# Starting the first expert-gather block during the tail of the first routing stage, and letting each gather window open before the previous one has fully drained

A Trainium2 kernel in raw Bass, reviewed for correctness before it was run.

## The reference

~~~python
import jax
import jax.numpy as jnp
from jax import lax
import numpy as np
D_MODEL = 1024
BATCH = 1
SEQ = 512
DEPTH = 2
N_A_LAYERS = DEPTH // 2
N_B_LAYERS = DEPTH - N_A_LAYERS
EPS = 1e-6
GLA_HEADS = 4
GLA_DK = D_MODEL // 2
GLA_DV = D_MODEL
GLA_HK = GLA_DK // GLA_HEADS
GLA_HV = GLA_DV // GLA_HEADS
GLA_GATE_RANK = 16
GLA_GATE_NORM = 16.0
GLA_CHUNK = 64
GLA_IN = 2 * GLA_DK + 2 * GLA_DV + GLA_GATE_RANK
FOX_HD = 64
FOX_HEADS = D_MODEL // FOX_HD
FOX_QBLOCK = 128
FOX_FGATE_BIAS = 2.0
PEER_HEADS = 8
PEER_NKEYS = 128
PEER_EXPERTS = PEER_NKEYS * PEER_NKEYS
PEER_TOPK = 16
PEER_DQ = 256
PEER_TOKBLOCK = 128
kernel_name = "yoco_gla_fox_peer_adaln"
F32 = jnp.float32
def _rms(x):
    x32 = x.astype(F32)
    return x32 * lax.rsqrt(jnp.mean(x32 * x32, axis=-1, keepdims=True) + EPS)
def rmsnorm_gain(x, g):
    return (_rms(x) * g.astype(F32)).astype(x.dtype)
def adaln(x, shift, scale):
    y = _rms(x) * (1.0 + scale[:, None, :].astype(F32)) + shift[:, None, :].astype(F32)
    return y.astype(x.dtype)
def gla_mixer(h, w_in, w_gate2, b_gate, o_norm, w_out):
    B, S, _ = h.shape
    C, H = GLA_CHUNK, GLA_HEADS
    nc = S // C
    proj = h @ w_in
    q, k, v, g, glow = jnp.split(
        proj, [GLA_DK, 2 * GLA_DK, 2 * GLA_DK + GLA_DV, 2 * GLA_DK + 2 * GLA_DV], axis=-1)
    gk = jax.nn.log_sigmoid((glow @ w_gate2 + b_gate).astype(F32)) / GLA_GATE_NORM
    def heads(t, hd):
        return t.reshape(B, nc, C, H, hd).transpose(1, 0, 3, 2, 4)
    qc = heads(q * (GLA_HK ** -0.5), GLA_HK)
    kc = heads(k, GLA_HK)
    vc = heads(v, GLA_HV)
    gc = heads(gk, GLA_HK)
    causal = jnp.tril(jnp.ones((C, C), dtype=bool))
    def step(state, inp):
        qb, kb, vb, gb = inp
        b = jnp.cumsum(gb, axis=-2)
        qf = qb.astype(F32)
        kf = kb.astype(F32)
        vf = vb.astype(F32)
        o_inter = jnp.einsum('bhtk,bhkv->bhtv', qf * jnp.exp(b), state)
        rel = jnp.where(causal[:, :, None], b[..., :, None, :] - b[..., None, :, :], -jnp.inf)
        attn = jnp.einsum('bhtk,bhsk,bhtsk->bhts', qf, kf, jnp.exp(rel))
        o = o_inter + jnp.einsum('bhts,bhsv->bhtv', attn, vf)
        b_last = b[..., -1:, :]
        state = (jnp.exp(b[..., -1, :])[..., None] * state
                 + jnp.einsum('bhsk,bhsv->bhkv', kf * jnp.exp(b_last - b), vf))
        return state, o.astype(vb.dtype)
    state0 = jnp.zeros((B, H, GLA_HK, GLA_HV), F32)
    _, o = lax.scan(step, state0, (qc, kc, vc, gc))
    o = o.transpose(1, 0, 3, 2, 4).reshape(B, S, H, GLA_HV)
    o = rmsnorm_gain(o, o_norm) * jax.nn.silu(g.reshape(B, S, H, GLA_HV))
    return o.reshape(B, S, GLA_DV) @ w_out
def fox_shared_kv(hk, w_kvf, b_f, k_norm):
    B, S, _ = hk.shape
    proj = hk @ w_kvf
    k, v, f = jnp.split(proj, [D_MODEL, 2 * D_MODEL], axis=-1)
    k = rmsnorm_gain(k.reshape(B, S, FOX_HEADS, FOX_HD), k_norm).transpose(0, 2, 1, 3)
    v = v.reshape(B, S, FOX_HEADS, FOX_HD).transpose(0, 2, 1, 3)
    log_f = jax.nn.log_sigmoid(f.astype(F32) + b_f.astype(F32))
    cum = jnp.cumsum(log_f, axis=1).transpose(0, 2, 1)
    return k, v, cum
def fox_mixer(h, k, v, cum, w_qg, q_norm, w_out):
    B, S, _ = h.shape
    QB = FOX_QBLOCK
    q, g = jnp.split(h @ w_qg, [D_MODEL], axis=-1)
    q = rmsnorm_gain(q.reshape(B, S, FOX_HEADS, FOX_HD), q_norm).transpose(0, 2, 1, 3)
    scale = FOX_HD ** -0.5
    diag = jnp.tril(jnp.ones((QB, QB), dtype=bool))
    outs = []
    for i in range(S // QB):
        lo, hi = i * QB, (i + 1) * QB
        s = jnp.einsum('bhqd,bhkd->bhqk', q[:, :, lo:hi], k[:, :, :hi]).astype(F32) * scale
        s = s + cum[:, :, lo:hi, None] - cum[:, :, None, :hi]
        mask = jnp.concatenate([jnp.ones((QB, lo), dtype=bool), diag], axis=1)
        p = jax.nn.softmax(jnp.where(mask, s, -jnp.inf), axis=-1)
        outs.append(jnp.einsum('bhqk,bhkd->bhqd', p.astype(v.dtype), v[:, :, :hi]))
    o = jnp.concatenate(outs, axis=2).transpose(0, 2, 1, 3).reshape(B, S, D_MODEL)
    o = o * jax.nn.sigmoid(g)
    return o @ w_out
def peer_ffn(h, w_q, sub_keys, u_tab, v_tab):
    B, S, D = h.shape
    TB, K, NK, PH = PEER_TOKBLOCK, PEER_TOPK, PEER_NKEYS, PEER_HEADS
    xt = h.reshape((B * S) // TB, TB, D)
    def block(xb):
        q = (xb @ w_q).reshape(TB, PH, 2, PEER_DQ // 2)
        s = jnp.einsum('thpd,hpnd->thpn', q, sub_keys).astype(F32)
        s_half, i_half = lax.top_k(s, K)
        cand = (s_half[:, :, 0, :, None] + s_half[:, :, 1, None, :]).reshape(TB, PH, K * K)
        top_s, top_c = lax.top_k(cand, K)
        i0 = jnp.take_along_axis(i_half[:, :, 0], top_c // K, axis=-1)
        i1 = jnp.take_along_axis(i_half[:, :, 1], top_c % K, axis=-1)
        idx = i0 * NK + i1
        gate = jax.nn.softmax(top_s, axis=-1)
        a = jax.nn.gelu(jnp.einsum('td,thkd->thk', xb, u_tab[idx]).astype(F32), approximate=False)
        w = (gate * a).astype(xb.dtype)
        return jnp.einsum('thk,thkd->td', w, v_tab[idx])
    return lax.map(block, xt).reshape(B, S, D)
def setup_inputs(seed: int = 0) -> dict:
    key = jax.random.key(seed)
    ks = jax.random.split(key, 21)
    def nrm(k, shape, scale):
        return jax.random.normal(k, shape, F32) * scale
    NA, NB, D = N_A_LAYERS, N_B_LAYERS, D_MODEL
    return {
        'x': nrm(ks[0], (BATCH, SEQ, D), 1.0),
        'c': nrm(ks[1], (BATCH, D), 1.0),
        'mod_w': nrm(ks[2], (DEPTH, D, 6 * D), 0.5 * D ** -0.5),
        'mod_b': nrm(ks[3], (DEPTH, 6 * D), 0.02),
        'gla_w_in': nrm(ks[4], (NA, D, GLA_IN), D ** -0.5),
        'gla_w_gate2': nrm(ks[5], (NA, GLA_GATE_RANK, GLA_DK), GLA_GATE_RANK ** -0.5),
        'gla_b_gate': nrm(ks[6], (NA, GLA_DK), 0.02),
        'gla_o_norm': 1.0 + nrm(ks[7], (NA, GLA_HV), 0.02),
        'gla_w_out': nrm(ks[8], (NA, GLA_DV, D), GLA_DV ** -0.5),
        'kv_mod_w': nrm(ks[9], (D, 2 * D), 0.5 * D ** -0.5),
        'kv_mod_b': nrm(ks[10], (2 * D,), 0.02),
        'fox_w_kvf': nrm(ks[11], (D, 2 * D + FOX_HEADS), D ** -0.5),
        'fox_b_f': FOX_FGATE_BIAS + nrm(ks[12], (FOX_HEADS,), 0.1),
        'fox_k_norm': 1.0 + nrm(ks[13], (FOX_HD,), 0.02),
        'fox_w_qg': nrm(ks[14], (NB, D, 2 * D), D ** -0.5),
        'fox_q_norm': 1.0 + nrm(ks[15], (NB, FOX_HD), 0.02),
        'fox_w_out': nrm(ks[16], (NB, D, D), D ** -0.5),
        'peer_w_q': nrm(ks[17], (DEPTH, D, PEER_HEADS * PEER_DQ), D ** -0.5),
        'peer_sub_keys': nrm(ks[18], (DEPTH, PEER_HEADS, 2, PEER_NKEYS, PEER_DQ // 2), (PEER_DQ // 2) ** -0.5),
        'peer_u': nrm(ks[19], (DEPTH, PEER_EXPERTS, D), D ** -0.5),
        'peer_v': nrm(ks[20], (DEPTH, PEER_EXPERTS, D), PEER_HEADS ** -0.5),
    }
def reference(x, c, mod_w, mod_b, gla_w_in, gla_w_gate2, gla_b_gate, gla_o_norm, gla_w_out,
              kv_mod_w, kv_mod_b, fox_w_kvf, fox_b_f, fox_k_norm, fox_w_qg, fox_q_norm, fox_w_out,
              peer_w_q, peer_sub_keys, peer_u, peer_v):
    shared = None
    for layer in range(DEPTH):
        if layer == N_A_LAYERS:
            kv_shift, kv_scale = jnp.split(c @ kv_mod_w + kv_mod_b, 2, axis=-1)
            shared = fox_shared_kv(adaln(x, kv_shift, kv_scale), fox_w_kvf, fox_b_f, fox_k_norm)
        mod = c @ mod_w[layer] + mod_b[layer]
        sh1, sc1, g1, sh2, sc2, g2 = jnp.split(mod, 6, axis=-1)
        h = adaln(x, sh1, sc1)
        if layer < N_A_LAYERS:
            mix = gla_mixer(h, gla_w_in[layer], gla_w_gate2[layer], gla_b_gate[layer],
                            gla_o_norm[layer], gla_w_out[layer])
        else:
            j = layer - N_A_LAYERS
            k_sh, v_sh, cum_sh = shared
            mix = fox_mixer(h, k_sh, v_sh, cum_sh, fox_w_qg[j], fox_q_norm[j], fox_w_out[j])
        x = x + g1[:, None, :] * mix
        h = adaln(x, sh2, sc2)
        x = x + g2[:, None, :] * peer_ffn(h, peer_w_q[layer], peer_sub_keys[layer],
                                          peer_u[layer], peer_v[layer])
    return x
_drawn_inputs = setup_inputs
def setup_inputs(seed=0):
    import zlib
    import numpy as np
    out = dict(_drawn_inputs(seed))
    spreads = {}
    factors = {'gla_b_gate': 4.718,
     'gla_o_norm': 3.425,
     'kv_mod_b': 5.52,
     'fox_b_f': 49.448,
     'fox_k_norm': 8.0,
     'fox_q_norm': 8.0}
    for name, (base, spread) in spreads.items():
        noise = np.random.default_rng([zlib.crc32(name.encode()), seed]).standard_normal(out[name].shape)
        drawn = base * np.exp(spread * noise) if base else spread * noise
        out[name] = jnp.asarray(drawn.astype(out[name].dtype))
    for name, factor in factors.items():
        out[name] = (out[name] * factor).astype(out[name].dtype)
    return out
~~~

## The kernel before

This version passed the check below.

Parts that the change does not touch are left out, as marked.

~~~python
from contextlib import ExitStack
import concourse.bass as bass
from concourse import mybir
F32 = mybir.dt.float32
U32 = mybir.dt.uint32
U8 = mybir.dt.uint8
ALU = mybir.AluOpType
ACT = mybir.ActivationFunctionType
AX_X = mybir.AxisListType.X
P = 128
D = 1024
SEQ = 512
DC = D // P
HALF = 256
NHALF = SEQ // HALF
TBH = HALF // P
EPS = 1e-6
GLA_H, GLA_HK, GLA_HV, RANK = 4, 128, 256, 16
FOX_H, FOX_HD = 16, 64
PH, NK, TOPK = 8, 128, 16
EXPERTS = NK * NK
HP = 2 * PH
NSEL = PH * TOPK
LEVELS = [64, 32, 16, 8, 4, 2, 1]
NEG = -3.0e38
TILES = {}
# ... lines 27 to 32 left out
NTILES = _n
WR = 4
MR = 8
COL_C = 0
COL_MODB = COL_C + DC
NMOD = 112
COL_BG = COL_MODB + NMOD
COL_ON = COL_BG + GLA_H
COL_KN = COL_ON + 2
COL_QN = COL_KN + 1
COL_BF = COL_QN + 1
NCOL = COL_BF + 1
K_ID, K_ONE, K_BD, K_NEG, K_ZERO, K_IOTA = 0, 128, 256, 384, 512, 640
NCONST = K_IOTA + 16
NSLOT = 8
PAIR = 2
SEMS = """x_loaded mask_loaded mixed const_loaded col_loaded small_loaded tile_started cpad_ready mod_tiles mods_ready
# ... lines 50 to 57 left out
def build(nc, xt, wt, uv, cols, consts, masks, small, wgate, out):
    ctx = ExitStack()
    with ctx:
        def sb(name, shape, dt=F32):
            return ctx.enter_context(nc.sbuf_tensor(name, shape, dt))
# ... lines 63 to 145 left out
        acc = ctx.enter_context(nc.psum_tensor("acc", [P, 2, 512], F32))
        banks = [ctx.enter_context(nc.psum_tensor(f"bank{i}", [P, 512], F32)) for i in range(6)]
        sem = {n: ctx.enter_context(nc.semaphore(n)) for n in SEMS}
        w_ready = [ctx.enter_context(nc.semaphore(f"w_ready{i}")) for i in range(WR)]
        row_ready = [ctx.enter_context(nc.semaphore(f"row_ready{i}")) for i in range(NSLOT)]
        x_mix = [[ctx.enter_context(nc.semaphore(f"x_mix{l}{h}")) for h in range(2)] for l in range(2)]
        x_ffn = [[ctx.enter_context(nc.semaphore(f"x_ffn{l}{h}")) for h in range(2)] for l in range(2)]
        bank_full = [ctx.enter_context(nc.semaphore(f"bank_full{i}")) for i in range(6)]
        bank_taken = [ctx.enter_context(nc.semaphore(f"bank_taken{i}")) for i in range(6)]
# ... lines 155 to 159 left out
        PLAN = [(None, [("gla", 0, 0), ("route", 0, 0)]),
# ... lines 161 to 164 left out
        ORDER = [key for _, stages in PLAN for key in stages]
        LN = {s: n for n, s in enumerate(ORDER)}
        RT = {s[1:]: n for n, s in enumerate([s for s in ORDER if s[0] == "route"])}
        GATHER = {n: key for key, n in RT.items()}
        fills = {}
        nfill, nfull = [0] * 6, [0] * 6
        order_of_tiles = []
        BLOCK_STEPS = NSEL // PAIR
        HALF_STEPS = TBH * BLOCK_STEPS
        position = {}
        window = [0, 0]
        def full(eng, name):
            keep_up[eng.engine](position[name])
            b, _, n = fills[name]
            eng.wait_ge(bank_full[b], n)
        def taken(eng, name):
            keep_up[eng.engine](position[name])
            b, n, _ = fills[name]
            eng.wait_ge(bank_taken[b], n)
        keep_up = {}
        def bank_of(name):
            return banks[fills[name][0]]
        def freed(ins, name):
            ins.then_inc(bank_taken[fills[name][0]], 1)
        def open_window(q):
            window[1] = 0 if q is None else (q + 1) * HALF_STEPS
        block = ctx.enter_context(nc.Block())
        @block.tensor
        def _(pe):
            keep_up[pe.engine] = lambda x: None
            open_window(None)
            begun = [0]
            credit = [0.0]
            def step(s):
                b = s // BLOCK_STEPS
                if s % BLOCK_STEPS == 0:
                    open_sums(b)
                for k in range(PAIR * s, PAIR * s + PAIR):
                    r = k % NSLOT
                    pe.wait_ge(sem["diag_ready"], k + 1)
                    sum_rows(r)
                begun[0] = s + 1
                if (s + 1) % BLOCK_STEPS == 0:
                    close_sums(b)
            def open_sums(b):
                if b:
                    pe.wait_ge(sem["acc_free"], b)
                for c in range(2):
                    mm = pe.matmul(acc[:, c], zeros, const[:, 0:512], start=True, stop=False)
                if b == 0:
                    mm.then_inc(sem["slots_used"], NSLOT)
# ... lines 216 to 229 left out
            def weave(us, quota=None):
                credit[0] += us
                while credit[0] >= pace[0]:
                    credit[0] -= pace[0]
                    if begun[0] < window[1]:
                        step(begun[0])
            def fill_gap(steps):
                for _ in range(steps):
                    if begun[0] < window[1]:
                        step(begun[0])
            pace = [3.0]
            def bank(name, b):
                if nfill[b]:
                    pe.wait_ge(bank_taken[b], nfill[b])
                nfill[b] += 1
                fills[name] = (b, nfill[b], None)
                position[name] = begun[0]
                return banks[b]
            def done(mm, name):
                b, n, _ = fills[name]
                nfull[b] += 1
                fills[name] = (b, n, nfull[b])
                position[name] = begun[0]
                mm.then_inc(bank_full[b], 1)
            def tile(which):
                j = len(order_of_tiles)
                order_of_tiles.append(which)
                pe.wait_ge(w_ready[j % WR], 16 * (j // WR + 1))
                return wring[:, j % WR], j
            def project(which, name, src, token_major=False):
                weave(3.5)
                w, j = tile(which)
                b = bank(name, 4 + j % 2)
                if not token_major:
                    for c in range(DC):
                        mm = pe.matmul(b[:, 0:HALF], w[:, c], src[:, c], start=c == 0, stop=c == DC - 1)
                        if c == 0:
                            mm.then_inc(sem["tile_started"], 1)
                else:
                    for tb in range(TBH):
                        for c in range(DC):
                            mm = pe.matmul(b[:, tb * P:(tb + 1) * P], src[:, c, tb * P:(tb + 1) * P], w[:, c],
                                           start=c == 0, stop=c == DC - 1)
                            if c == 0 and tb == 0:
                                mm.then_inc(sem["tile_started"], 1)
                done(mm, name)
            def mods(name, b, first, count):
                bank(name, b)
                j0 = len(order_of_tiles)
                order_of_tiles.extend(range(first, first + count))
                with pe.Fori(0, count // MR) as i:
                    for r in range(MR):
                        slot = (j0 + r) % WR
                        pe.wait_ge(w_ready[slot], i * (16 * MR // WR) + 16 * ((j0 + r) // WR + 1))
                        for c in range(DC):
                            mm = pe.matmul(banks[b][0:MR, bass.ds(i * P, P)], cpad[:, c, MR - 1 - r:2 * MR - 1 - r],
                                           wring[:, slot, c], start=r == 0 and c == 0,
                                           stop=r == MR - 1 and c == DC - 1)
                            if c == 0:
                                mm.then_inc(sem["tile_started"], 1)
                        mm.then_inc(sem["mod_tiles"], 1)
            def mod_columns(n, count, parts=("",)):
                for part in parts:
                    taken(pe, f"mod.{n}{part}")
                b = bank(f"modT.{n}", 3)
                for g in range(count // MR):
                    mm = pe.transpose(b[:, g * MR:(g + 1) * MR], mod_rows[n][:, g * P:(g + 1) * P], ident[0:MR, 0:MR])
                done(mm, f"modT.{n}")
            def adaln(key):
                n = LN[key]
                fill_gap(1)
                pe.wait_ge(sem["sq_ready"], n + 1)
                b = bank(f"ms{n}", 0)
                for c in range(DC):
                    mm = pe.matmul(b[:, 0:HALF], ones, hT[:, c], start=c == 0, stop=c == DC - 1)
                done(mm, f"ms{n}")
                if key == ("gla", 0, 1):
                    mod_columns(2, 64, ("a", "b"))
                fill_gap(2)
                pe.wait_ge(sem["h_ready"], DC * (n + 1))
            def gla(key):
# ... lines 311 to 402 left out
            def route(key):
# ... lines 404 to 406 left out
                for b4 in range(4):
                    name = f"htok{r}.{b4}"
                    b = bank(name, b4)
                    tb, half = b4 // 2, b4 % 2
                    for i in range(4):
                        mm = pe.transpose(b[:, i * P:(i + 1) * P], hT[:, half * 4 + i, tb * P:(tb + 1) * P], ident)
                    done(mm, name)
                for j in range(HP):
                    project(TILES[f"pq{l}"] + j, f"pq{r}.{j}", hT)
                fill_gap(1)
                taken(pe, f"pq{r}.{HP - 1}")
                for tb in range(TBH):
                    for kt in range(2):
                        w, _ = tile(TILES[f"keys{l}"] + kt)
                        for half in range(2):
                            name = f"s{r}.{tb}.{2 * kt + half}"
                            b = bank(name, 2 * kt + half)
                            for i in range(4):
                                mm = pe.matmul(b[:, i * P:(i + 1) * P],
                                               r_q[:, kt * 8 + half * 4 + i, tb * P:(tb + 1) * P],
                                               w[:, half * 4 + i], start=True, stop=True)
                                if half == 0 and i == 0:
                                    mm.then_inc(sem["tile_started"], 1)
                            done(mm, name)
                if r == 0:
                    mods("mod.2a", 4, 48, 32)
                    mods("mod.2b", 5, 80, 32)
            def gather(q):
                for b in range(TBH * q, TBH * q + TBH):
                    open_sums(b)
                    with pe.Fori(0, NSEL // NSLOT) as i:
                        for r in range(NSLOT):
                            pe.wait_ge(sem["diag_ready"], i * NSLOT + (b * NSEL + r + 1))
                            sum_rows(r)
                    close_sums(b)
            def fox(key):
                hf = key[2]
                adaln(key)
                pe.wait_ge(sem["hk_ready"], DC * (hf + 1))
                b = bank(f"f{hf}", 1)
                for c in range(DC):
                    mm = pe.matmul(b[0:FOX_H, 0:HALF], wsmall[:, 1, c], f_hk[:, c], start=c == 0, stop=c == DC - 1)
                done(mm, f"f{hf}")
                def norm(what, i, sq_no):
                    pe.wait_ge(sem["fsq_ready"], 4 * hf + sq_no + 1)
                    for half in range(2):
                        name = f"fms{hf}.{what}{i}.{half}"
                        b = bank(name, 2 + half)
                        for m in range(2):
                            mm = pe.matmul(b[:, m * HALF:(m + 1) * HALF], blockdiag, f_sq[:, 2 * half + m],
                                           start=True, stop=True)
                        done(mm, name)
                for c in range(DC):
# ... lines 460 to 485 left out
                def turn(u):
                    tb, h = units[u]
                    pe.wait_ge(sem["pn_ready"], len(units) * hf + u + 1)
                    b = bank(f"pt{hf}.{u}", 2)
                    for kb in range(TBH * hf + tb + 1):
# ... lines 491 to 504 left out
                scores(0)
                for u in range(len(units) + 1):
                    if u + 1 < len(units):
                        scores(u + 1)
                    weave(1.0)
                    if u < len(units):
                        turn(u)
                    weave(1.0)
                    if u:
                        mix(u - 1)
                    weave(0.9)
                fill_gap(1)
                pe.wait_ge(sem["fgated"], hf + 1)
                for c in range(DC):
                    project(TILES["fox_out"] + c, f"mix1{hf}.{c}", f_o)
            pe.wait_ge(sem["const_loaded"], 16)
            pe.wait_ge(sem["cpad_ready"], 1)
            mods("mod.0", 3, 0, 16)
            mod_columns(0, 16)
            for q, stages in PLAN:
                open_window(q)
                pace[0] = {0: 3.0, 1: 3.6, 2: 3.6}.get(q, 3.0)
                if q is not None and not stages:
                    gather(q)
                for key in stages:
                    {"gla": gla, "route": route, "fox": fox}[key[0]](key)
                    if key[0] == "route":
                        while begun[0] < window[1]:
                            step(begun[0])
        @block.sync
        def _(sp):
            keep_up[sp.engine] = lambda x: None
            open_window(None)
            sp.dma_start(col[:], cols).then_inc(sem["col_loaded"], 16)
            sp.dma_start(const[:], consts).then_inc(sem["const_loaded"], 16)
            sp.dma_start(view(tmp, 7168, 8 * P), masks).then_inc(sem["mask_loaded"], 16)
            sp.dma_start(xT[:], xt.rearrange("(c p) t -> p c t", p=P)).then_inc(sem["x_loaded"], 16)
            sp.dma_start(wsmall[:].rearrange("p a c n -> p (a c n)"), small).then_inc(sem["small_loaded"], 16)
            sp.dma_start(wg2[:], wgate).then_inc(sem["small_loaded"], 16)
            at = 0
            while at < len(order_of_tiles):
                n = 1
                while at + n < len(order_of_tiles) and order_of_tiles[at + n] == order_of_tiles[at] + n:
                    n += 1
                first = order_of_tiles[at]
                if at == 0 or n < 2 * WR or at % WR:
                    head = min(n, WR) if at == 0 else (n if n < 2 * WR else (-at) % WR)
                    for j in range(at, at + head):
                        if j >= WR:
# ... lines 554 to 571 left out
        def _(dve):
# ... lines 573 to 578 left out
            def link(ins):
                mark(ins)
                settle()
            def mod_batch(n, first, count):
                full(dve, f"modT.{n}")
                at = slice(first, first + count)
                link(dve.tensor_tensor(mod[:, at], banks[3][:, 0:count], col[:, COL_MODB + first:COL_MODB + first + count],
                                       ALU.add))
                link(dve.tensor_scalar(mod1[:, at], mod[:, at], 1.0, None, ALU.add))
                dve.sem_inc(bank_taken[3], 1)
                dve.sem_inc(sem["mods_ready"], 1)
            def adaln(key):
# ... lines 591 to 597 left out
                link(dve.reciprocal(rms[:], rms[:]))
                dve.tensor_tensor(hT[:], xT[:, :, half_of(hf)],
                                  rms[:].rearrange("p (o t) -> p o t", o=1).to_broadcast([P, DC, HALF]),
                                  ALU.mult).then_inc(sem["xn_ready"], 1)
            def add_residual(l, hf, names, gate_at, signal):
                for c in range(DC):
                    full(dve, names[c])
                    x = xT[:, c, half_of(hf)]
                    freed(dve.scalar_tensor_tensor(x, bank_of(names[c])[:, 0:HALF], mod[:, gate_at + c:gate_at + c + 1],
                                                   x, ALU.mult, ALU.add), names[c])
                dve.drain().then_inc(signal, DC)
            dotted, weighed, added, here, credit = [0], [0], [0], [0], [0.0]
            def begin(q):
                dve.wait_ge(sem["route_ready"], TBH * (q + 1))
                b, n, _ = fills[f"htok{q}.3"]
                dve.wait_ge(bank_taken[b], n)
            def dot(r, q, tb):
                u = ring[:, r, 0:D]
                dve.tensor_tensor_reduce(u, u, htok[:, q % 2, tb], 1.0, 0.0, ALU.mult, ALU.add,
                                         dots[:, r:r + 1]).then_inc(sem["dot_ready"], 1)
            def weigh(r, gate_of):
                dve.tensor_scalar(diag[:, r], ident, acts[:, r:r + 1], gate_of, ALU.mult, ALU.mult)\
                   .then_inc(sem["diag_ready"], 1)
            def add_block(b):
                l, hf = GATHER[b // TBH]
                tb = b % TBH
                dve.wait_ge(sem["acc_full"], 2 * b + 2)
                for c in range(DC):
                    at = hf * HALF + tb * P
                    x = xT[:, c, at:at + P]
                    ins = dve.scalar_tensor_tensor(x, acc[:, c // 4, (c % 4) * P:(c % 4 + 1) * P],
                                                   mod[:, 48 * l + 40 + c:48 * l + 41 + c], x, ALU.mult, ALU.add)
                    if c < DC - 1:
                        ins.then_inc(x_ffn[l][hf], 1)
                ins.then_inc(sem["acc_free"], 1)
                dve.wait_ge(sem["acc_free"], b + 1)
                dve.sem_inc(x_ffn[l][hf], 1)
                if tb == TBH - 1:
                    dve.sem_inc(sem["dots_done"], 1)
            def catch_up(x):
                for at in range(here[0], min(x, window[1]) + 1):
                    here[0] = at
                    keep_step(at)
            def keep_step(x):
                while dotted[0] < min(x + 2, window[1]) or weighed[0] < min(x + 1, window[1]):
                    s = dotted[0]
                    if s < min(x + 2, window[1]):
                        dotted[0] += 1
                        if s % HALF_STEPS == 0:
                            begin(s // HALF_STEPS)
                        b = s // BLOCK_STEPS
                        for k in range(PAIR * s, PAIR * s + PAIR):
                            r = k % NSLOT
                            dve.wait_ge(row_ready[r], 16 * (k // NSLOT + 1))
                            dot(r, b // TBH, b % TBH)
                    w = weighed[0]
                    if w < min(x + 1, window[1]) and (w < dotted[0] - 1 or dotted[0] == window[1]
                                                      or dotted[0] >= min(x + 2, window[1])):
                        weighed[0] += 1
                        b = w // BLOCK_STEPS
                        dve.wait_ge(sem["gelu_ready"], w + 1)
                        for k in range(PAIR * w, PAIR * w + PAIR):
                            at = k - b * NSEL + b % TBH * NSEL
                            weigh(k % NSLOT, gate[:, b // TBH % 2, at:at + 1])
                while added[0] < x // BLOCK_STEPS:
                    added[0] += 1
                    add_block(added[0] - 1)
            def work(us):
                credit[0] += us
                while credit[0] >= 3.2:
                    credit[0] -= 3.2
                    catch_up(here[0] + 1)
            def told(name, n):
                position[name, n] = here[0]
            keep_up[dve.engine] = catch_up
            open_window(None)
            def log_sigmoid_first(z, a, signal):
                dve.scalar_tensor_tensor(a, z, -1.0, z, ALU.mult, ALU.min).then_inc(signal, 1)
# ... lines 676 to 801 left out
            def route(key):
# ... lines 803 to 805 left out
                for tb in range(TBH):
# ... lines 807 to 819 left out
                    for side in range(2):
                        tc = r_tc.rearrange("p a b -> p (a b)")
                        if side == 0:
                            link(dve.tensor_scalar(r_hu, tc, 4, None, ALU.logical_shift_right))
                        else:
                            link(dve.tensor_scalar(r_hu, tc, TOPK - 1, None, ALU.bitwise_and))
                        link(dve.tensor_copy(r_hf, r_hu))
# ... lines 827 to 836 left out
                        dve.wait_ge(sem["acc_full"], 2 * TBH * (r - 1))
                    mine = slice(tb * NSEL, (tb + 1) * NSEL)
                    link(dve.scalar_tensor_tensor(r_hf, r_sel[:, 0], float(NK), r_sel[:, 1], ALU.mult, ALU.add))
                    mark(dve.tensor_scalar(idx[:, r % 2, mine], r_hf, float(l * EXPERTS), None, ALU.add))
                    dve.wait_ge(sem["top_exp"], TBH * r + tb + 1)
                    link(dve.tensor_reduce(r_sum, r_ts, AX_X, ALU.add))
                    link(dve.reciprocal(r_sum, r_sum))
                    dve.tensor_tensor(gate[:, r % 2, mine].rearrange("p (h k) -> p h k", h=PH), r_ts,
                                      r_sum.unsqueeze(2).to_broadcast([P, PH, TOPK]), ALU.mult)\
                       .then_inc(sem["route_ready"], 1)
                    dve.drain().then_inc(sem["s_free"], 1)
                    told("s_free", TBH * r + tb + 1)
            def gather(q):
                begin(q)
                l, hf = GATHER[q]
                for tb in range(TBH):
                    b = TBH * q + tb
                    with dve.Fori(0, NSEL // NSLOT) as i:
                        for pr in range(NSLOT // PAIR):
                            for r in range(PAIR * pr, PAIR * pr + PAIR):
                                dve.wait_ge(row_ready[r], i * 16 + 16 * (b * NSEL // NSLOT + 1))
                                dot(r, q, tb)
                            dve.wait_ge(sem["gelu_ready"], i * (NSLOT // PAIR) + (b * NSEL // PAIR + pr + 1))
                            for r in range(PAIR * pr, PAIR * pr + PAIR):
                                weigh(r, gate[:, q % 2, bass.ds(i * NSLOT + (tb * NSEL + r), 1)])
                    add_block(b)
            def fox(key):
                hf = key[2]
                if hf == 0:
                    link(dve.tensor_scalar(qn8[:], col[:, COL_QN:COL_QN + 1], FOX_HD ** -0.5, None, ALU.mult))
# ... lines 867 to 877 left out
                dve.tensor_tensor_scan(ncum[:, at:at + HALF], one_row, f_z,
                                       ncum[:, at - 1:at] if hf else 0.0, ALU.mult, ALU.subtract)\
                   .then_inc(sem["cum_ready"], 1)
                def norm(x, what, i, sq_no, gain):
# ... lines 882 to 904 left out
                for u in range(nu):
# ... lines 906 to 913 left out
                    dve.tensor_scalar(p, p, f_inv[:, at], None, ALU.mult).then_inc(sem["pn_ready"], 1)
                catch_up(position[f"mix{hf}.{nu - 1}"])
                dve.wait_ge(sem["fsig_exp"], hf + 1)
                link(dve.tensor_scalar(f_e, f_e, 1.0, None, ALU.add))
# ... lines 918 to 920 left out
            dve.wait_ge(sem["col_loaded"], 16)
            link(dve.memset(cpad[:], 0.0))
            dve.tensor_copy(cpad[:, :, MR - 1:MR], col[:, COL_C:COL_C + DC].unsqueeze(2)).then_inc(sem["cpad_ready"], 1)
            dve.wait_ge(sem["const_loaded"], 16)
            mod_batch(0, 0, 16)
            for q, stages in PLAN:
                open_window(q)
                if q is not None and not stages:
                    gather(q)
                for key in stages:
                    {"gla": gla, "route": route, "fox": fox}[key[0]](key)
                    if key[0] == "route":
                        catch_up(window[1])
        @block.scalar
        def _(act):
            chain = [0]
            def link(ins):
                chain[0] += 1
                ins.then_inc(sem["act_chain"], 1)
                act.wait_ge(sem["act_chain"], chain[0])
            activated, summed, here = [0], [0], [0]
            def take_sums(b):
                act.wait_ge(sem["acc_full"], 2 * b + 1)
                act.activation(htok[:, b // TBH % 2, b % TBH], acc[:].rearrange("p a b -> p (a b)"), ACT.Copy)\
                   .then_inc(sem["otok_ready"], 1)
            def catch_up(x):
                for at in range(here[0], min(x, window[1]) + 1):
                    here[0] = at
                    keep_step(at)
            def keep_step(x):
                while activated[0] < min(x + 1, window[1]):
                    s = activated[0]
                    activated[0] += 1
                    at = slice(PAIR * s % NSLOT, PAIR * s % NSLOT + PAIR)
                    act.wait_ge(sem["dot_ready"], PAIR * (s + 1))
                    act.activation(acts[:, at], dots[:, at], ACT.Gelu).then_inc(sem["gelu_ready"], 1)
                while summed[0] < x // BLOCK_STEPS:
                    take_sums(summed[0])
                    summed[0] += 1
            keep_up[act.engine] = catch_up
            open_window(None)
            def x_is_ready(key):
# ... lines 963 to 970 left out
            def adaln(key):
# ... lines 972 to 982 left out
                act.wait_ge(sem["xn_ready"], n + 1)
                act.wait_ge(sem["mods_ready"], 3 if l == 1 else (1 if kind == "gla" else 2))
                if kind == "fox":
                    for c in range(DC):
# ... lines 987 to 1006 left out
            def gla(key):
# ... lines 1008 to 1037 left out
                if g == 0:
                    take_mods("mod.1", mod_rows[1], 48)
                taken(act, f"o{g}.{TBH - 1}.1")
                act.wait_ge(sem["ql_ready"], 8 * (g + 1))
                act.wait_ge(sem["kl_ready"], 8 * (g + 1))
                act.activation(g_sq, g_o, ACT.Square).then_inc(sem["sqo_ready"], 1)
                catch_up(position[f"mso{g}.1"])
                act.wait_ge(sem["mso_ready"], g + 1)
                act.activation(g_rs, g_rs, ACT.Sqrt).then_inc(sem["rmso_ready"], 1)
                act.activation(g_sq, g_g, ACT.Exp, scale=-1.0).then_inc(sem["silu_exp"], 1)
            def route(key):
                r = RT[key[1:]]
                adaln(key)
                if r >= 2:
                    act.wait_ge(sem["dots_done"], r - 1)
                for b4 in range(4):
                    tb, half = b4 // 2, b4 % 2
                    take(f"htok{r}.{b4}", htok[:, r % 2, tb, half * 512:(half + 1) * 512])
                for j in range(HP):
                    take(f"pq{r}.{j}", r_q[:, j], 1.0, left)
                for tb in range(TBH):
                    n = TBH * r + tb
                    if tb:
                        catch_up(position["s_free", n])
                        act.wait_ge(sem["s_free"], n)
                    for b4 in range(4):
                        take(f"s{r}.{tb}.{b4}", r_s[:, 4 * b4:4 * b4 + 4], 1.0, four)
                    catch_up(position["top_ready", n + 1])
                    act.wait_ge(sem["top_ready"], n + 1)
                    act.activation(r_ts, r_ts, ACT.Exp).then_inc(sem["top_exp"], 1)
                if r == 0:
                    take_mods("mod.2a", mod_rows[2][:, 0:512], 80)
                    take_mods("mod.2b", mod_rows[2][:, 512:1024], NMOD)
            def gather(q):
                for b in range(TBH * q, TBH * q + TBH):
                    with act.Fori(0, NSEL // NSLOT) as i:
                        for pr in range(NSLOT // PAIR):
                            at = slice(PAIR * pr, PAIR * pr + PAIR)
# ... lines 1076 to 1078 left out
            def fox(key):
                hf = key[2]
                adaln(key)
                catch_up(position[f"f{hf}"])
                act.wait_ge(sem["fgate_abs"], hf + 1)
                link(act.activation(f_a, f_a, ACT.Exp))
                act.activation(f_a, f_a, ACT.Ln, bias=1.0).then_inc(sem["fgate_soft"], 1)
                def square(x, after):
                    taken(act, after)
                    act.activation(f_sq, x, ACT.Square).then_inc(sem["fsq_ready"], 1)
                def root(sq_no):
                    catch_up(position[f"fms{hf}.{'kkqq'[sq_no]}{sq_no % 2}.1"])
                    act.wait_ge(sem["fms_ready"], 4 * hf + sq_no + 1)
                    act.activation(f_rs, f_rs, ACT.Sqrt).then_inc(sem["frms_ready"], 1)
# ... lines 1093 to 1117 left out
                for u in range(nu):
# ... lines 1119 to 1121 left out
                    if u >= 2:
                        catch_up(position[f"pt{hf}.{u}"])
                        act.wait_ge(sem["mixed"], nu * hf + u - 1)
                    take(f"pt{hf}.{u}", f_pt[:, u % 2, 0:keys], 1.0, lambda b: b[:, 0:keys])
# ... lines 1126 to 1130 left out
            def heads(hf, u):
                tb, half = u // FOX_H, u % FOX_H // 8
                catch_up(position[f"mix{hf}.{u}"])
                act.wait_ge(sem["mixed"], TBH * FOX_H * hf + u + 1)
                freed(act.activation(f_o[:, 4 * half:4 * half + 4, tb * P:(tb + 1) * P], four(banks[3][:]), ACT.Copy),
                      f"fo{hf}.{tb}.{half}")
            take_mods("mod.0", mod_rows[0], 16)
            for q, stages in PLAN:
                open_window(q)
                if q is not None and not stages:
                    gather(q)
                for key in stages:
                    {"gla": gla, "route": route, "fox": fox}[key[0]](key)
                    if key[0] == "route":
                        catch_up(window[1])
        @block.gpsimd
        def _(pool):
            fetched = [0]
            def catch_up(x):
                while fetched[0] < min(x + 3, window[1]):
                    s = fetched[0]
                    fetched[0] += 1
                    b = s // BLOCK_STEPS
                    if s % BLOCK_STEPS == 0:
                        pool.wait_ge(sem["route_ready"], b + 1)
                    at = PAIR * s - b * NSEL + b % TBH * NSEL
                    r = PAIR * s % NSLOT
                    pool.wait_ge(sem["slots_used"], PAIR * s + PAIR)
                    for i in range(PAIR):
                        pool.indirect_dma_start(ring[:, r + i], None, uv,
                                                bass.IndirectOffsetOnAxis(ap=idx[:, b // TBH % 2, at + i:at + i + 1], axis=0))\
                            .then_inc(row_ready[r + i], 16)
            keep_up[pool.engine] = catch_up
            open_window(None)
            def gla(key):
                g = key[2]
                taken(pool, f"k{g}.3")
                e3 = g_e.rearrange("p (a b) -> p a b", a=GLA_H)
                for lev in range(8):
                    if lev:
                        i = 2 * lev - 1 if lev < 7 else 15
                        catch_up(position[f"g{g}.{i}" if i < DC else f"v{g}.{i - DC}"])
                    if lev < 7:
# ... lines 1174 to 1179 left out
            def gather(q):
                for tb in range(TBH):
                    b = TBH * q + tb
                    pool.wait_ge(sem["route_ready"], b + 1)
                    with pool.Fori(0, NSEL // NSLOT) as i:
                        for pr in range(NSLOT // PAIR):
                            r = PAIR * pr
                            pool.wait_ge(sem["slots_used"], i * NSLOT + (b * NSEL + r + PAIR))
                            pool.nop(nofuse=True)
                            pool.tensor_copy(idx_now[:, r:r + PAIR], idx[:, q % 2, bass.ds(i * NSLOT + (tb * NSEL + r), PAIR)])\
                                .then_inc(sem["idx_staged"], 1)
                            pool.wait_ge(sem["idx_staged"], i * (NSLOT // PAIR) + (tb * NSEL // PAIR + pr + 1))
                            pool.nop(nofuse=True)
                            for s in range(r, r + PAIR):
                                pool.indirect_dma_start(ring[:, s], None, uv,
                                                        bass.IndirectOffsetOnAxis(ap=idx_now[:, s:s + 1], axis=0))\
                                    .then_inc(row_ready[s], 16)
            for q, stages in PLAN:
                open_window(q)
                if q is not None and not stages:
                    gather(q)
                for key in stages:
                    if key[0] == "gla":
                        gla(key)
                    if key[0] == "route":
                        catch_up(window[1])
def layout(inputs):
    import numpy as np
    a = {k: np.asarray(v) for k, v in inputs.items()}
    def tiles(w):
        return w.reshape(DC, P, -1, P).transpose(2, 1, 0, 3)
    def small(w):
        return w.reshape(DC, P, -1).transpose(1, 0, 2)
    def column(v):
        return v.reshape(-1, P).T
    gla_in = a["gla_w_in"][0]
    kvf = a["fox_w_kvf"]
    wide = GLA_IN_WIDE
    keys = a["peer_sub_keys"].reshape(2, HP, NK, P)
    wt = np.empty((NTILES, P, DC, P), np.float32)
    for name, part in (("mod0", tiles(a["mod_w"][0])), ("mod1", tiles(a["mod_w"][1])), ("kvmod", tiles(a["kv_mod_w"])),
# ... lines 1221 to 1225 left out
                       ("fox_out", tiles(a["fox_w_out"][0]))):
        wt[TILES[name]:TILES[name] + len(part)] = part
    uv = np.empty((2 * EXPERTS, 2 * D), np.float32)
    uv[:, :D] = a["peer_u"].reshape(-1, D)
# ... lines 1230 to 1256 left out
GLA_IN_WIDE = 2 * GLA_H * GLA_HK + 2 * GLA_H * GLA_HV
def kernel(**inputs):
# ... lines 1259 to 1263 left out
    args = [nc.dram_tensor(f"in_{n}", a.shape, mybir.dt.from_np(a.dtype), kind="ExternalInput").ap()
            for n, a in arrays.items()]
    args.append(nc.dram_tensor("out_xt", (D, SEQ), F32, kind="ExternalOutput").ap())
# ... lines 1267 to 1270 left out
~~~

## The change

The gather pipeline (dot, GELU, weighting, row sum) used to wait until both 128-token blocks of a half had been routed. The change lets block 0 start as soon as its own routing is done, while the second block is still being routed. The PE streams the layer-1 and shared-KV modulation weights in four groups of 16 tiles and runs four gather steps after each group. Later windows open at the end of each routing stage but the last, so fetch, dot and GELU can run one to three steps across the boundary.

~~~diff
--- before.py
+++ after.py
@@ -187,8 +187,16 @@
         def freed(ins, name):
             ins.then_inc(bank_taken[fills[name][0]], 1)
         def open_window(q):
             window[1] = 0 if q is None else (q + 1) * HALF_STEPS
+        def open_block():
+            window[1] = BLOCK_STEPS
+        def end_of_window(q):
+            end = window[1] if q is not None else 0
+            after = 0 if q is None else q + 1
+            if after < len(GATHER) - 1:
+                open_window(after)
+            return end
         block = ctx.enter_context(nc.Block())
         @block.tensor
         def _(pe):
             keep_up[pe.engine] = lambda x: None
@@ -272,18 +280,20 @@
                                            start=c == 0, stop=c == DC - 1)
                             if c == 0 and tb == 0:
                                 mm.then_inc(sem["tile_started"], 1)
                 done(mm, name)
-            def mods(name, b, first, count):
-                bank(name, b)
+            def mods(name, b, first, count, at=0):
+                if not at:
+                    bank(name, b)
                 j0 = len(order_of_tiles)
                 order_of_tiles.extend(range(first, first + count))
                 with pe.Fori(0, count // MR) as i:
                     for r in range(MR):
                         slot = (j0 + r) % WR
                         pe.wait_ge(w_ready[slot], i * (16 * MR // WR) + 16 * ((j0 + r) // WR + 1))
+                        pe.nop(nofuse=True)
                         for c in range(DC):
-                            mm = pe.matmul(banks[b][0:MR, bass.ds(i * P, P)], cpad[:, c, MR - 1 - r:2 * MR - 1 - r],
+                            mm = pe.matmul(banks[b][0:MR, bass.ds(i * P + at, P)], cpad[:, c, MR - 1 - r:2 * MR - 1 - r],
                                            wring[:, slot, c], start=r == 0 and c == 0,
                                            stop=r == MR - 1 and c == DC - 1)
                             if c == 0:
                                 mm.then_inc(sem["tile_started"], 1)
@@ -428,10 +438,13 @@
                                 if half == 0 and i == 0:
                                     mm.then_inc(sem["tile_started"], 1)
                             done(mm, name)
                 if r == 0:
-                    mods("mod.2a", 4, 48, 32)
-                    mods("mod.2b", 5, 80, 32)
+                    open_block()
+                    for first, name, b, at in ((48, "mod.2a", 4, 0), (64, "mod.2a", 4, 256),
+                                               (80, "mod.2b", 5, 0), (96, "mod.2b", 5, 256)):
+                        mods(name, b, first, 16, at)
+                        fill_gap(4)
             def gather(q):
                 for b in range(TBH * q, TBH * q + TBH):
                     open_sums(b)
                     with pe.Fori(0, NSEL // NSLOT) as i:
@@ -528,9 +541,10 @@
                     gather(q)
                 for key in stages:
                     {"gla": gla, "route": route, "fox": fox}[key[0]](key)
                     if key[0] == "route":
-                        while begun[0] < window[1]:
+                        end = end_of_window(q)
+                        while begun[0] < end:
                             step(begun[0])
         @block.sync
         def _(sp):
             keep_up[sp.engine] = lambda x: None
@@ -606,12 +620,12 @@
                     freed(dve.scalar_tensor_tensor(x, bank_of(names[c])[:, 0:HALF], mod[:, gate_at + c:gate_at + c + 1],
                                                    x, ALU.mult, ALU.add), names[c])
                 dve.drain().then_inc(signal, DC)
             dotted, weighed, added, here, credit = [0], [0], [0], [0], [0.0]
-            def begin(q):
-                dve.wait_ge(sem["route_ready"], TBH * (q + 1))
-                b, n, _ = fills[f"htok{q}.3"]
-                dve.wait_ge(bank_taken[b], n)
+            def begin(b):
+                dve.wait_ge(sem["route_ready"], b + 1)
+                htok_bank, n, _ = fills[f"htok{b // TBH}.3"]
+                dve.wait_ge(bank_taken[htok_bank], n)
             def dot(r, q, tb):
                 u = ring[:, r, 0:D]
                 dve.tensor_tensor_reduce(u, u, htok[:, q % 2, tb], 1.0, 0.0, ALU.mult, ALU.add,
                                          dots[:, r:r + 1]).then_inc(sem["dot_ready"], 1)
@@ -642,10 +656,10 @@
                 while dotted[0] < min(x + 2, window[1]) or weighed[0] < min(x + 1, window[1]):
                     s = dotted[0]
                     if s < min(x + 2, window[1]):
                         dotted[0] += 1
-                        if s % HALF_STEPS == 0:
-                            begin(s // HALF_STEPS)
+                        if s % BLOCK_STEPS == 0:
+                            begin(s // BLOCK_STEPS)
                         b = s // BLOCK_STEPS
                         for k in range(PAIR * s, PAIR * s + PAIR):
                             r = k % NSLOT
                             dve.wait_ge(row_ready[r], 16 * (k // NSLOT + 1))
@@ -845,13 +859,14 @@
                                       r_sum.unsqueeze(2).to_broadcast([P, PH, TOPK]), ALU.mult)\
                        .then_inc(sem["route_ready"], 1)
                     dve.drain().then_inc(sem["s_free"], 1)
                     told("s_free", TBH * r + tb + 1)
+                    if TBH * r + tb == 0:
+                        open_block()
             def gather(q):
-                begin(q)
-                l, hf = GATHER[q]
                 for tb in range(TBH):
                     b = TBH * q + tb
+                    begin(b)
                     with dve.Fori(0, NSEL // NSLOT) as i:
                         for pr in range(NSLOT // PAIR):
                             for r in range(PAIR * pr, PAIR * pr + PAIR):
                                 dve.wait_ge(row_ready[r], i * 16 + 16 * (b * NSEL // NSLOT + 1))
@@ -929,9 +944,9 @@
                     gather(q)
                 for key in stages:
                     {"gla": gla, "route": route, "fox": fox}[key[0]](key)
                     if key[0] == "route":
-                        catch_up(window[1])
+                        catch_up(end_of_window(q))
         @block.scalar
         def _(act):
             chain = [0]
             def link(ins):
@@ -1059,8 +1074,10 @@
                     n = TBH * r + tb
                     if tb:
                         catch_up(position["s_free", n])
                         act.wait_ge(sem["s_free"], n)
+                        if n == 1:
+                            open_block()
                     for b4 in range(4):
                         take(f"s{r}.{tb}.{b4}", r_s[:, 4 * b4:4 * b4 + 4], 1.0, four)
                     catch_up(position["top_ready", n + 1])
                     act.wait_ge(sem["top_ready"], n + 1)
@@ -1141,9 +1158,9 @@
                     gather(q)
                 for key in stages:
                     {"gla": gla, "route": route, "fox": fox}[key[0]](key)
                     if key[0] == "route":
-                        catch_up(window[1])
+                        catch_up(end_of_window(q))
         @block.gpsimd
         def _(pool):
             fetched = [0]
             def catch_up(x):
@@ -1201,9 +1218,9 @@
                 for key in stages:
                     if key[0] == "gla":
                         gla(key)
                     if key[0] == "route":
-                        catch_up(window[1])
+                        catch_up(end_of_window(q))
 def layout(inputs):
     import numpy as np
     a = {k: np.asarray(v) for k, v in inputs.items()}
     def tiles(w):
~~~

## The check

The check is the build for the chip, then a run in the instruction-level simulator with its race detector on. The run must end, and the outputs must be finite and agree with the reference within bounds. The ways it can end:

A. it passes
B. a data race: two accesses to the same memory (SBUF, PSUM or DRAM) that nothing orders, a PSUM bank conflict among them
C. a semaphore race: a wait that different increments can meet, or an increment or clear that is not ordered with a wait and can change what the wait sees
D. deadlock or hang: instructions wait on each other for ever, whether the build finds the cycle, the simulator stops, or the run times out
E. NaN or inf turns up in an output or on the way
F. wrong values: finite, but they differ from the reference by more than the check allows
G. a read of memory that was never written or still holds another tile's data, or an access out of bounds
H. the build refuses the kernel: no space, an operand or instruction that the hardware rules do not allow, or a check of the builder such as low-precision accumulation
I. the chip stops the program with an error

## The review, before the run

**Window boundaries after route 0: safe.**
- `end_of_window(0)` returns 128 and opens 256. DVE may then dot steps 128–129, ACT may activate step 128, and Pool may fetch through 130.
- Fetch 130 needs `slots_used` ≥ 262, which is 8 initial credits plus 254, so PE steps through 126. PE runs to 128 regardless.
- This is the same pattern as the existing crossing at step 64.
- `after < len(GATHER) - 1` keeps window 3 closed for the `Fori` gather.

**Per-block `begin(b)`: safe.** It waits `route_ready` ≥ b+1. Within block 1 of route 0 the window is 64, so DVE never waits on its own later increment.

**Buffers: safe as far as shown.**
- `idx` and `gate` are split by `mine`, so routing block 1 does not touch block 0's columns.
- `htok` alternates by q%2, guarded by `dots_done`.
- A `diag` slot is rewritten only after `row_ready`, which follows `slots_used` from PE.

**Split `mods`: values are safe.**
- Columns `i * P + at` are 0, 128, 256, 384 in banks 4 and 5. Each accumulation group closes before the next starts, so `start` clearing the bank's bits is harmless.
- Tile order and the 80 and 112 totals of `mod_tiles` are unchanged. ACT cannot empty a bank between its halves.

**First step of block 0: live.** Pool needs `slots_used` from `open_sums(0)`, which PE reaches after the first 16 tiles. ACT's `full` on `s0.1.0` does `catch_up(0)` and GELU 0, matching DVE's step 0.

**Least trusted: ACT's lookahead at the end of route 0.** The kernel's rule is that an engine runs `catch_up(position[...])` before any wait whose producer sits behind PE gather steps. The modulation wait now sits behind such steps.
- PE runs 16 tiles, steps 0–3, 16 tiles, steps 4–7, 16 tiles, steps 8–11, 16 tiles, steps 12–15.
- So `mod_tiles` ≥ 112, which `take_mods("mod.2b", ..., NMOD)` requires, comes only after step 11.
- Step 11 waits `diag_ready` ≥ 24, hence GELU steps 0–11 from this same ACT.
- ACT's last shown catch-up is `position["top_ready", n + 1]`, the DVE step count X when block 1's top-k ends.
- `mods` never calls `done`, so `position["mod.2a"]` stays 0 and `position["mod.2b"]` stays 8. Even a catch-up on those names would stop at GELU 8.
- If X < 11, ACT waits for PE, PE for `diag_ready`, DVE for `gelu_ready`, and nothing moves.

**There is also an upper bound.**
- DVE keeps taking steps through `work` after `top_ready`, ending at Y. ACT no longer catches up to Y, because `end_of_window(None)` returns 0.
- ACT's next target is probably the `ms` position, 17 (16 plus `fill_gap(1)`). It then needs `xn_ready` from DVE.
- If Y ≥ 18, DVE waits for a GELU that ACT has not reached.

**Estimating X and Y.** One step is credited per 3.2 µs of `work`.
- Sixteen top-16 searches over 128 and eight over 256 plausibly cost 30–45 µs, so X is about 9–14.
- Index selection adds about four steps, so Y is about 13–19.
- The safe region is X ≥ 11 and Y ≤ 17. No shown line enforces either bound, and the `work` amounts are not visible.

**Numerics and build.** No arithmetic changes. `pe.nop(nofuse=True)` only separates the wait from the matmul.

Chances: A 0.41, B 0.05, C 0.02, D 0.44, E 0.01, F 0.02, G 0.02, H 0.02, I 0.01.

Forecast: D

## The result

The version deadlocked.

~~~text
DeadlockException: Deadlock detected!
simulate(): machine quiescent with 50 timeline(s) still parked — deadlock:
  core 0 I-13269: parked on SemWait { wait: SyncWait { sync_type: semaphore, id: 108, ant_name: Some("mod_tiles"), wait_mode: sem_ge_imm, wait_value: Some(112), wait_reg: None }, receive_overhead_ns: 8 }
  core 0 I-13271: parked on DeviceAcquire { device: Engine { engine: Activation, component: WAIT_STAGE }, role: OTHER, parts: DeviceParts { mask: 65535, mode: 0 } }
  core 0 I-1434: parked on DeviceAcquire { device: Engine { engine: PE, component: WAIT_STAGE }, role: OTHER, parts: DeviceParts { mask: 65535, mode: 0 } }
  core 0 I-1434: parked on SemWait { wait: SyncWait { sync_type: semaphore, id: 148, ant_name: Some("diag_ready"), wait_mode: sem_ge_imm, wait_value: Some(21), wait_reg: None }, receive_overhead_ns: 29 }
  core 0 I-1435: parked on DeviceAcquire { device: Engine { engine: PE, component: WAIT_STAGE }, role: OTHER, parts: DeviceParts { mask: 65535, mode: 0 } }
  core 0 I-1437: parked on DeviceAcquire { device: Engine { engine: PE, component: WAIT_STAGE }, role: OTHER, parts: DeviceParts { mask: 65535, mode: 0 } }
  core 0 I-1438: parked on DeviceAcquire { device: Engine { engine: PE, component: WAIT_STAGE }, role: OTHER, parts: DeviceParts { mask: 65535, mode: 0 } }
  core 0 I-1440: parked on DeviceAcquire { device: Engine { engine: PE, component: WAIT_STAGE }, role: OTHER, parts: DeviceParts { mask: 65535, mode: 0 } }
  core 0 I-1441: parked on DeviceAcquire { device: Engine { engine: PE, component: WAIT_STAGE }, role: OTHER, parts: DeviceParts { mask: 65535, mode: 0 } }
  core 0 I-1443: parked on DeviceAcquire { device: Engine { engine: PE, component: WAIT_STAGE }, role: OTHER, parts: DeviceParts { mask: 65535, mode: 0 } }
  core 0 I-1444: parked on DeviceAcquire { device: Engine { engine: PE, component: WAIT_STAGE }, role: OTHER, parts: DeviceParts { mask: 65535, mode: 0 } }
  core 0 I-15156: parked on SemWait { wait: SyncWait { sync_type: semaphore, id: 145, ant_name: Some("slots_used"), wait_mode: sem_ge_imm, wait_value: Some(30), wait_reg: None }, receive_overhead_ns: 8 }
  core 0 I-18029: parked on SemWait { wait: SyncWait { sync_type: semaphore, id: 106, ant_name: Some("tile_started"), wait_mode: sem_ge_reg, wait_value: None, wait_reg: Some("SP_tmp_7438") }, receive_overhead_ns: 0 }
  core 0 I-18306: parked on DeviceAcquire { device: Engine { engine: DVE, component: WAIT_STAGE }, role: OTHER, parts: DeviceParts { mask: 65535, mode: 0 } }
[cut]
~~~

## The repair

A later version passed the same check. Against the failing version:

~~~diff
--- before.py
+++ after.py
@@ -292,18 +292,19 @@
                         pe.wait_ge(w_ready[slot], i * (16 * MR // WR) + 16 * ((j0 + r) // WR + 1))
                         pe.nop(nofuse=True)
                         for c in range(DC):
                             mm = pe.matmul(banks[b][0:MR, bass.ds(i * P + at, P)], cpad[:, c, MR - 1 - r:2 * MR - 1 - r],
                                            wring[:, slot, c], start=r == 0 and c == 0,
                                            stop=r == MR - 1 and c == DC - 1)
                             if c == 0:
                                 mm.then_inc(sem["tile_started"], 1)
                         mm.then_inc(sem["mod_tiles"], 1)
+                position[name] = begun[0]
             def mod_columns(n, count, parts=("",)):
                 for part in parts:
                     taken(pe, f"mod.{n}{part}")
                 b = bank(f"modT.{n}", 3)
                 for g in range(count // MR):
                     mm = pe.transpose(b[:, g * MR:(g + 1) * MR], mod_rows[n][:, g * P:(g + 1) * P], ident[0:MR, 0:MR])
                 done(mm, f"modT.{n}")
             def adaln(key):
                 n = LN[key]
~~~

## Why

The fault is a stale position on the two modulation banks. `bank(name, b)` sets `position[name] = begun[0]` when a bank is opened. The rewritten `mods` calls it only `if not at:`, and `mods` never calls `done`, so the entry is not refreshed. The caller now puts gather steps between the two halves of each bank: `mods(name, b, first, 16, at)` followed by `fill_gap(4)`. Before the change nothing stood between the tiles of a bank, so the opening position was good enough.

PE's code order in route 0 is therefore:
- 16 tiles, steps 0–3, then 16 tiles, steps 4–7;
- 16 tiles, steps 8–11, then the last 16 tiles, steps 12–15.

`position["mod.2b"]` is taken when bank 5 is opened and stays 8. The second half of that bank lies behind step 11.

The tool's values fit this order.
- PE is parked on `diag_ready` 21. The wait is `k + 1`, so k = 20, the first row of step 10, inside the third `fill_gap(4)`.
- `mod_tiles` then stands at 16 + 32 + 32 + 16 = 96.
- The parked wait for 112 is the one in `take_mods("mod.2b", mod_rows[2][:, 512:1024], NMOD)`, on ACT.
- PE passed `diag_ready` 20, so GELUs 0–9 had run.
- DVE's weigh of step 10 waits `gelu_ready` ≥ 11, which is GELU 10.

On ACT, the wait for 112 comes first and GELU 10 comes after it. On PE, step 10 comes first and the last 16 tiles come after it. ACT waits for those tiles, PE waits for the weigh of step 10, and that weigh needs GELU 10. The cycle is closed.

Two other waits follow from this one. `slots_used` 30 is Pool's fetch of step 14. With 8 initial credits and 20 rows used by steps 0–9, the count is 28. `tile_started` is waited on with a register of SP, whose weight stream stalls because PE starts no further tile.

The repair is one line at the end of `mods`: `position[name] = begun[0]`. It makes `mod.2a` 4 and `mod.2b` 12. A catch-up to 12 on ACT issues GELUs 0–12 before the wait for 112, and step 11 needs only GELUs 0–11. For `mod.2a`, 80 tiles lie behind steps 0–3, and the catch-up now covers 0–4. For `mod.0` and `mod.1` no gather step has begun, so nothing changes.

This is a cure. The position is counted from PE's own code order, so ACT's wait for 112 no longer depends on how far an earlier DVE position happened to carry ACT. The other printed lines of the repair are context.

Some of this is inferred. The body of `take_mods` is left out. That it catches up to `position[name]` follows from the repair's effect: PE's own `keep_up` does nothing, and ACT is the shown user of these names. Why ACT had reached GELU 9 rather than 8 is not shown directly; `position["top_ready", n + 1]` is the likely source. The DVE entry's own wait is cut off.

## On a chip

The same hang would be expected on a chip, not run there. The cycle is in the semaphore waits and the per-engine order in the code, and the Trainium skill's "PSUM — Partial Sum Buffer" page says the ScalarE and VectorE queues are strict FIFO and that matmuls start and complete in program order. Its "Debugging Trainium Hangs" page lists an unsatisfiable set of waits as a cause of kernel hangs.

## The review in hindsight

The forecast was right, and the deciding step was laying out PE's sequence as "16 tiles, steps 0–3, 16 tiles, steps 4–7, 16 tiles, steps 8–11, 16 tiles" and placing ACT's wait for 112 against it. Noticing that "`mods` never calls `done`", so that `position["mod.2b"]` stays 8, names the line the repair mends.

The estimate of X as "about 9–14" fits the dump: `diag_ready` 21 unmet with 20 met puts ACT at GELU 9, which means X was 9 if `position["top_ready", n + 1]` was what carried it there.

One part was not borne out. The upper bound, that DVE could run to a step ACT had not reached because `end_of_window(None)` returns 0, was given equal standing. The repair leaves `end_of_window` alone and passes, so that hazard did not bite in that run.

The odds of 0.44 against 0.41 were also thin. The stale position could be established from the code alone: a bank whose recorded position is 8 has tiles behind step 11. Once that holds, passing would rest on an unrelated DVE position being large enough, and the `work` amounts that set it are left out, so some doubt was justified.

## What to carry to other kernels

When engines agree at build time on how far each must have run before a wait, record that point where the producer's last increment is emitted, not where the buffer is opened. When a change puts new cross-engine work inside a previously unbroken group of instructions, recount every recorded position and every wait that lies behind the new work. For each wait, list what the producer does before its final increment, and check that the waiting engine has already issued its own share of it.
